# A change to a kernel

A Trainium2 kernel in raw Bass. Each change is traced through the code before it is run; then its result is given, and at the end why.

## The inputs

From the reference program:

~~~python
D_MODEL = 1024
BATCH = 1
SEQ = 256
DEPTH = 1
DEC_BATCH = 8
DEC_SEQ = 1
PAST_LEN = 2048
PAGE_SIZE = 128
SSD_HEADS = 16
SSD_HEADDIM = 64
SSD_D = SSD_HEADS * SSD_HEADDIM
SSD_GROUPS = 2
D_STATE = 128
CONV_W = 4
CONV_DIM = SSD_D + 2 * SSD_GROUPS * D_STATE
SSD_CHUNK = 64
HG_HEADS = 8
HG_DK = 128
HG_DV = 128
HG_D = HG_HEADS * HG_DV
HG_CHUNK = 32
D_MIX = SSD_D + HG_D
IN_SPLITS = (SSD_D, CONV_DIM, SSD_HEADS, HG_HEADS * HG_DK, HG_HEADS * HG_DK, HG_D, HG_D)
IN_COLS = sum(IN_SPLITS)
N_EGROUPS = 4
EXPERTS_PER_GROUP = 4
N_EXPERTS = N_EGROUPS * EXPERTS_PER_GROUP
EXPERT_FF = 512
TOP_K = 2
PLE_DIM = 256
EPS = 1e-6
kernel_name = 'hybrid_ssd_hgrn2_hmoe_decode_step'
~~~

The reference program's inputs, by name, type and shape:

~~~text
x_prompt: float32 [1, 256, 1024]
x_sample: float32 [8, 1, 1024]
state_ssm: float32 [1, 8, 16, 64, 128]
state_conv: float32 [1, 8, 3, 1536]
state_hgrn: float32 [1, 8, 8, 128, 128]
p_prompt: float32 [1, 1, 256, 256]
p_sample: float32 [1, 8, 1, 256]
norm_mix_w: float32 [1, 1024]
w_in: float32 [1, 1024, 6672]
conv_w: float32 [1, 4, 1536]
conv_b: float32 [1, 1536]
dt_bias: float32 [1, 16]
a_log: float32 [1, 16]
d_skip: float32 [1, 16]
ssd_norm_w: float32 [1, 1024]
lb_logits: float32 [2, 1024]
hg_norm_w: float32 [1, 1024]
w_out: float32 [1, 2048, 1024]
norm_ffn_w: float32 [1, 1024]
w_router_group: float32 [1, 1024, 4]
b_router_group: float32 [1, 4]
w_router_expert: float32 [1, 1024, 16]
b_router_expert: float32 [1, 4, 4]
w_exp_gate: float32 [1, 16, 1024, 512]
w_exp_up: float32 [1, 16, 1024, 512]
w_exp_down: float32 [1, 16, 512, 1024]
norm_ple_w: float32 [1, 1024]
w_ple_gate: float32 [1, 1024, 1024]
w_ple_proj: float32 [1, 256, 1024]
final_norm_w: float32 [1024]
~~~

## The kernel

This version passes the check below. Parts that the changes do not touch are left out, as marked.

~~~python
from contextlib import ExitStack
import concourse.bass as bass
import numpy as np
from concourse import mybir
ALU = mybir.AluOpType
ACT = mybir.ActivationFunctionType
AX = mybir.AxisListType
F32 = mybir.dt.float32
P = 128
D = 1024
NP_, NS = 256, 8
T = NP_ + NS
KT = D // P
H, HD, N = 16, 64, 128
G = 2
# ... lines 16 to 18 left out
HH, DK, DV = 8, 128, 128
E, EG, EPG, FF = 16, 4, 4, 512
# ... lines 21 to 24 left out
ARENA = 43400
# ... lines 26 to 28 left out
P_X, P_Q, P_F, P_V, P_Z, P_G = 0, 12, 20, 28, 36, 44
NPROJ = 52
# ... lines 31 to 33 left out
K_IOTA = K_W4 + 4
K_TOK = K_IOTA + 384
K_EPS = K_TOK + 3
K_N = K_EPS + 1
R_CW, R_CB, R_SN, R_HN, R_MIX, R_FFN, R_PLE, R_FIN, R_LB = 0, 48, 60, 68, 76, 84, 92, 100, 108
# ... lines 39 to 59 left out
        self.at = {}
    def add(self, *name):
        self.at[name] = len(self.at)
    def __getitem__(self, name):
        return self.at[name if isinstance(name, tuple) else (name,)]
class ExpertSems:
    def __init__(self, sem, k):
        def pair(name):
# ... lines 68 to 74 left out
        self.rows, self.sent = pair("rows"), pair("sent")
def make_jobs():
    a, v = JobList(), JobList()
    for ft in range(KT):
# ... lines 79 to 86 left out
    for tt in range(2):
# ... lines 88 to 91 left out
    for g in range(G):
# ... lines 93 to 97 left out
    for n in range(P_F - 4, P_V + 4):
        a.add("proj", n)
# ... lines 100 to 103 left out
    for i in range(2):
        a.add("st", i)
    for n in range(P_V + 4, P_V + 8):
        a.add("proj", n)
    for tt in range(2):
# ... lines 109 to 112 left out
    for h in range(HH):
        for tt in range(2):
            for b in range(2):
                v.add("lv", h, tt, b)
        v.add("off", h)
        if h:
            v.add("os", h - 1)
# ... lines 120 to 130 stand in the diff
    for c in range(KT):
        v.add("mix", c)
    a.add("norm", 1)
    v.add("rt")
    for tt in range(3):
# ... lines 136 to 139 left out
    for ft in range(KT):
        v.add("yt", ft)
# ... lines 142 to 148 left out
    for tt in range(3):
# ... lines 150 to 152 left out
def build(nc, ins, outs, consts):
    ja, jv = make_jobs()
    ds = bass.ds
    def dram(name, shape):
        return nc.dram_tensor(name, shape, F32, kind="Internal").ap()
    bc_rows = dram("bc_rows", (NS, 2 * G * N))
    v_rows = dram("v_rows", (NS, HH * DV))
# ... lines 160 to 166 left out
    with ctx:
        def sb(name, shape):
            return ctx.enter_context(nc.sbuf_tensor(name, shape, F32))
        def sem(name):
            return ctx.enter_context(nc.semaphore(name))
        K = sb("K", [P, K_N])
# ... lines 173 to 180 left out
        arena = sb("arena", [P, ARENA])
        used = [0]
        def carve(*shape, at=None):
            if at is not None:
                used[0] = at
            n = int(np.prod(shape))
            v = arena[:, used[0]:used[0] + n]
            used[0] += n
            assert used[0] <= ARENA, used[0]
            if len(shape) == 1:
                return v
            names = "abcd"[:len(shape)]
            return v.rearrange(f"p ({' '.join(names)}) -> p {' '.join(names)}",
                               **{c: s for c, s in zip(names, shape)})
        PR = carve(NPROJ, T)
        W = carve(2, 4096)
        smalls = carve(900)
        early = used[0]
        CV = carve(CT, T)
        vtok = carve(2, D)
        temp = used[0]
        slot0 = early + 2 * KT * T
        xdt = carve(2, D)
        xw = carve(2, D)
        btok = carve(2, G * N)
        CBm = carve(G, 384)
# ... lines 207 to 216 stand in the diff
        drow = carve(P)
        crow = carve(CONV)
        convu = carve(CT, NS, 3)
        assert used[0] <= decode
        AM = carve(2, H, P, at=P_Z * T)
        rows_a = vtok[:, :, :].rearrange("p a b -> p (a b)")
        tail, bcs = rows_a[:, 0:CONV], rows_a[0:NS, CONV:CONV + 2 * G * N]
# ... lines 224 to 230 stand in the diff
        klt = carve(2, 2, P)
        assert used[0] <= decode
        KL = [carve(2, NP_, at=KT * T), carve(2, NP_)]
        assert used[0] <= P_Q * T
        stage_h = carve(HH, DV, at=early)
        vb = carve(2, HH * DV)
        assert used[0] <= early + CT * T
        vss = stage_h[0:NS, :, :].rearrange("p a b -> p (a b)")
        KK = sq
        ysq, osq, ms = PR[:, P_Z:P_Z + 8], PR[:, P_V:P_V + 8], PR[:, P_Q:P_Q + 8]
        htok = carve(3, D, at=early)
        EW = [carve(3, 4096, at=slot0), carve(3, 4096, at=0)]
        xg = carve(2, D)
        xgT = carve(2, KT, P)
        sil = carve(2, FF)
        act = carve(2, FF)
# ... lines 247 to 253 stand in the diff
        slot1 = carve(3, E)
        pairs = carve(3, 2, D, at=0)
        acc = carve(3, D)
        WP = carve(2, 4096, at=slot0)
        wpp = carve(2, D)
        ptok = carve(3, PLE)
        assert used[0] <= slot0 + 12288
        pT = carve(2, T, at=12288)
# ... lines 262 to 264 left out
        def small(*shape):
# ... lines 266 to 268 left out
            assert sm[0] <= 900
# ... lines 270 to 284 left out
        av = small(3, H)
        wdec = small(2, H)
        ea = small(H)
        DX = small(NS, KT)
        EX = small(NS, KT)
        xds = small(NS, KT)
        yss = small(NS, KT)
# ... lines 292 to 303 left out
        row_of = ctx.enter_context(nc.sbuf_tensor("rows", [P, 2, 3 * E], mybir.dt.uint32))
        most = ctx.enter_context(nc.sbuf_tensor("most", [P, 1], mybir.dt.int32))
        dtx = sq[0:NS, 0:4, :].rearrange("p a b -> p (a b)")[:, 0:D]
        eax = sq[0:NS, 4:8, :].rearrange("p a b -> p (a b)")[:, 0:D]
        bank = [ctx.enter_context(nc.psum_tensor(f"bank{i}", [P, 512], F32)) for i in range(8)]
        a_full, a_took = sem("a_full"), sem("a_took")
        v_full, v_took = sem("v_full"), sem("v_took")
# ... lines 311 to 317 stand in the diff
        sq_done, norm_done = sem("sq_done"), sem("norm_done")
        dve, o_dve = sem("dve"), sem("o_dve")
# ... lines 320 to 324 left out
        am_ready = sem("am_ready")
        xw_ready = sem("xw_ready")
# ... lines 327 to 334 stand in the diff
        hg_sig, hg_fk = sem("hg_sig"), sem("hg_fk")
        drow_ready = sem("drow_ready")
        mixers_done = sem("mixers_done")
        lb_exp, lb_in = sem("lb_exp"), sem("lb_in")
        qk_ready, kl_ready = sem("qk_ready"), sem("kl_ready")
        at_ready = sem("at_ready")
        vs_out, vb_in = sem("vs_out"), [sem("vb_in0"), sem("vb_in1")]
# ... lines 342 to 344 left out
        y_raw, gate_silu, sq_m, sd_m, mixed = (sem("y_raw"), sem("gate_silu"), sem("sq_m"), sem("sd_m"),
                                               sem("mixed"))
# ... lines 347 to 358 left out
        def _(eng):
            eng.dma_start(K[:, :], consts).then_inc(ld_k, 16)
            for i, (t0, n) in enumerate(TOK):
                src = ins["x_prompt"][0, t0:t0 + n] if i < 2 else ins["x_sample"][:, 0]
                eng.dma_start(xtok[0:n, i], src).then_inc(ld_x[i], 16)
            starts = ([C_X + 512 * g for g in range(3)] + [C_Q + 512 * g for g in range(6)] +
                      [C_Z + 512 * g for g in range(2)] + [C_Q + 3 * D + 512 * g for g in range(2)])
            for g, c in enumerate(starts):
                if g >= 2:
                    eng.wait_ge(a_full, ja["proj", 4 * g - 5] + 1)
                eng.dma_start(W[:, g % 2].rearrange("p (k c) -> p k c", k=KT), w_in[:, :, c:c + 512]
                              ).then_inc(w_slot[g % 2], 16)
            def w_out_group(g):
                if g < 2:
                    eng.wait_ge(a_full, ja["proj", 4 * (11 + g) + 3] + 1)
# ... lines 374 to 388 left out
            def ple_weights(done):
                eng.dma_start(ptok[:, 0:2], ins["p_prompt"][0, 0].rearrange("(t p) c -> p t c", p=P)).then_inc(done, 16)
                eng.dma_start(ptok[0:NS, 2], ins["p_sample"][0, :, 0]).then_inc(done, 16)
# ... lines 392 to 396 left out
            eng.wait_ge(a_took, ja["sth", HH - 1] + 1)
# ... lines 398 to 428 left out
            for k in range(TOP_K):
                r = pair_rows[k * T:(k + 1) * T]
                eng.dma_start(pairs[:, 0:2, k], r[0:NP_].rearrange("(t p) d -> p t d", p=P)).then_inc(pair_in, 16)
                eng.dma_start(pairs[0:NS, 2, k], r[NP_:T]).then_inc(pair_in, 16)
            for tt, (t0, n) in enumerate(TOK):
                eng.wait_ge(a_took, ja["out", tt, 1] + 1)
                dst = outs[0][0, t0:t0 + n] if tt < 2 else outs[1][:, 0]
                eng.dma_start(dst, ostage[0:n, tt]).then_inc(o_store, 16)
# ... lines 437 to 451 stand in the diff
            eng.dma_start(dtb, ins["dt_bias"][0:1].to_broadcast([P, H])).then_inc(ld_s, 16)
            eng.dma_start(alog, ins["a_log"][0:1].to_broadcast([P, H])).then_inc(ld_s, 16)
            eng.dma_start(wr[:, :, 0:4], ins["w_router_group"][0].rearrange("(k p) c -> p k c", p=P)).then_inc(ld_r, 16)
            eng.dma_start(wr[:, :, 4:20], ins["w_router_expert"][0].rearrange("(k p) c -> p k c", p=P)).then_inc(ld_r, 16)
            eng.dma_start(rb[:, 0:4], ins["b_router_group"][0:1].to_broadcast([P, 4])).then_inc(ld_r, 16)
            eng.dma_start(rb[:, 4:20], ins["b_router_expert"][0:1].rearrange("o g e -> o (g e)").to_broadcast([P, E])
                          ).then_inc(ld_r, 16)
# ... lines 459 to 473 stand in the diff
            eng.wait_ge(bcs_out, 16)
            for b in range(2):
                bc_load(b)
            eng.wait_ge(a_took, ja["tail", 2] + 1)
            eng.dma_start(outs[3][0, 0], tail[0:3]).then_inc(tail_out, 16)
            eng.dma_start(outs[6][0, :, 2], tail[3:11]).then_inc(tail_out, 16)
            for b in range(NS):
# ... lines 481 to 487 stand in the diff
            def s2_store(b):
                eng.wait_ge(s2_new, HH * (b + 1))
# ... lines 490 to 495 stand in the diff
            eng.dma_start(outs[2][0, 0].rearrange("h p n -> (h p) n").rearrange("(f q) n -> q f n", q=P),
                          stage).then_inc(st_out, 16)
            eng.wait_ge(a_took, ja["vs", 1] + 1)
            eng.dma_start(v_rows, vss).then_inc(vs_out, 16)
            eng.wait_ge(vs_out, 16)
            for b in range(2):
                vb_load(b)
            for b in range(NS):
                s2_store(b)
                if b + 2 < NS:
# ... lines 506 to 509 left out
            eng.wait_ge(a_took, ja["sth", HH - 1] + 1)
            eng.dma_start(outs[4][0, 0].rearrange("h k v -> k h v"), stage_h).then_inc(store, 16)
            n_store += 1
            eng.wait_ge(store, 16 * n_store)
# ... lines 514 to 520 stand in the diff
            for p in range(2):
                eng.memset(xg[:, p], 0.0).then_inc(xg_clear, 1)
            def gather(m, t, base):
# ... lines 524 to 526 left out
                eng.indirect_dma_start(
                    out=xg[:, p], out_offset=None, in_=h_rows,
                    in_offset=bass.IndirectOffsetOnAxis(ap=row_of[:, 0, base + t:base + t + 1], axis=0),
                    bounds_check=T - 1, oob_is_err=False).then_inc(m.rows[p], 16)
# ... lines 531 to 558 left out
        def _(eng):
            mm = nc.tensor.matmul
# ... lines 561 to 563 left out
            def open_a(*name):
                n = ja[name]
# ... lines 566 to 572 left out
            def norm_part(k, c):
                ps = open_a("norm", k) if c == 0 else bank[ja["norm", k] % 4]
                eng.wait_ge(sq_done, k * KT + c + 1)
                last = mm(ps[:, 0:T], ones, sq[:, c], start=(c == 0), stop=(c == KT - 1))
                if c == KT - 1:
                    last.then_inc(a_full, 1)
            eng.wait_ge(ld_k, 16)
            for ft in range(KT):
                ps = open_a("xT", ft)
                for i, (t0, n) in enumerate(TOK):
                    if ft == 0:
# ... lines 584 to 599 stand in the diff
                ps = bank[(n_bank + j) % 4]
                for k in range(KT):
                    last = mm(ps[:, 0:T], w[:, k, j * P:(j + 1) * P], hT[:, k], start=(k == 0), stop=(k == KT - 1))
                last.then_inc(a_full, 1)
            def proj_group(g):
                eng.wait_ge(w_slot[g % 2], 16 * (g // 2 + 1))
                for j in range(4):
                    if g == 0 and j == 0:
                        eng.wait_ge(norm_done, KT)
                    n = ja["proj", 4 * g]
                    proj_tile(g % 2, j, n, n)
# ... lines 611 to 614 left out
            for i, (t0, n) in enumerate(TOK):
                for k in range(KT):
                    last = mm(ps[0:n, H * i:H * i + H], hT[:, k, t0:t0 + n], wdt[:, k], start=(k == 0), stop=(k == KT - 1))
# ... lines 618 to 632 left out
            last.then_inc(a_full, 1)
# ... lines 634 to 644 left out
            after = K[:, K_AFTER:K_AFTER + P]
            mm(ps[:, 0:H], after, av[:, 0], start=True, stop=False)
            mm(ps[:, 0:H], ones, av[:, 1], start=False, stop=True)
            mm(ps[:, H:2 * H], after, av[:, 1], start=True, stop=True).then_inc(a_full, 1)
            for i in range(3):
# ... lines 650 to 652 left out
                last.then_inc(a_full, 1)
# ... lines 654 to 666 left out
            def diff(h):
                ps = open_a("diff", h)
                eng.wait_ge(am_ready, 2)
# ... lines 670 to 673 left out
                mm(ps[:, NP_:384], AM[:, 1, h], causal, start=True, stop=True, skip_group_check=True).then_inc(a_full, 1)
# ... lines 675 to 690 left out
            for i in range(2):
# ... lines 692 to 697 left out
                last.then_inc(a_full, 1)
            proj_group(8)
            eng.wait_ge(a_took, ja["proj", P_V + 7] + 1)
            for tt in range(2):
                for half in range(2):
# ... lines 703 to 706 left out
                    last.then_inc(a_full, 1)
            for half in range(2):
# ... lines 709 to 711 left out
                last.then_inc(a_full, 1)
            def levels(h):
                qk, hl = QK[h // 2 % 2], h % 2
# ... lines 715 to 728 left out
                mm(ps[:, 0:P], qk[:, hl, 7, 0:P], qk[:, hl, 7, P:NP_], start=True, stop=True).then_inc(v_full, 1)
# ... lines 730 to 735 left out
            def head_out(h):
                hl = h % 2
                hc = slice(h * P, (h + 1) * P)
                ps = open_a("klt", h)
                eng.wait_ge(kl_ready, h // 2 + 1)
                for tt in range(2):
                    last = nc.tensor.transpose(ps[:, tt * P:(tt + 1) * P], KL[h // 2 % 2][:, hl, tt * P:(tt + 1) * P], ident)
                last.then_inc(a_full, 1)
                ps = open_a("o", h)
                eng.wait_ge(at_ready, 2 * (h + 1))
                eng.wait_ge(v_took, jv["off", h] + 1)
                mm(ps[:, 0:NP_], vtok[:, 0, hc], AT[:, hl, 0:NP_], start=True, stop=False, skip_group_check=True)
                mm(ps[:, P:NP_], vtok[:, 1, hc], AT[:, hl, NP_:384], start=False, stop=True, skip_group_check=True
                   ).then_inc(a_full, 1)
                ps = open_a("sth", h)
                eng.wait_ge(a_took, ja["klt", h] + 1)
                for tt in range(2):
                    last = mm(ps[:, 0:DV], klt[:, hl, tt], vtok[:, tt, hc], start=(tt == 0), stop=(tt == 1))
                last.then_inc(a_full, 1)
            for h in range(HH):
# ... lines 756 to 758 left out
                if h == Y_NORM_AT:
                    for g in range(G):
                        ps = open_a("yn", g)
                        eng.wait_ge(sq_m, 1)
                        for j in range(4):
                            last = mm(ps[:, 0:T], ones, ysq[:, 4 * g + j], start=(j == 0), stop=(j == 3))
                        last.then_inc(a_full, 1)
                g = 9 + h // 2
# ... lines 767 to 775 stand in the diff
                s = (13 + g) % 2
                if 0 in ks:
# ... lines 778 to 783 left out
                for k in ks:
                    if c == 0 and k >= KT:
                        eng.wait_ge(mixed, k + 1)
                    x = PR[:, k] if k < KT else PR[:, P_F + k - KT]
                    last = mm(ps[:, 0:T], w[:, k, (c % 2) * P:(c % 2) * P + P], x, start=(k == 0), stop=(k == 15))
# ... lines 789 to 792 left out
            for h in range(HH):
                ps = open_a("on", h)
                eng.wait_ge(sq_m, 2 + h // 4)
                mm(ps[:, 0:T], ones, osq[:, h], start=True, stop=True).then_inc(a_full, 1)
            for c in range(4):
                mix(c, range(KT, 16))
            for c in range(4, KT):
                mix(c, range(16))
                norm_part(1, c - 4)
            for c in range(4, KT):
                norm_part(1, c)
# ... lines 804 to 806 left out
            for i, (t0, n) in enumerate(TOK):
                for k in range(KT):
                    last = mm(ps[0:n, 20 * i:20 * i + 20], hT[:, k, t0:t0 + n], wr[:, k], start=(k == 0), stop=(k == KT - 1))
            last.then_inc(v_full, 1)
            for i, (t0, n) in enumerate(TOK):
                for half in range(2):
# ... lines 813 to 815 left out
                    last.then_inc(a_full, 1)
            eng.wait_ge(mt_ready, 3)
            ps = open_v("cnt")
            for i in range(4):
                c = slice(E * i, E * i + E)
                for k in range(min(i + 1, 3)):
                    last = mm(ps[:, c], ones if k < i else K[:, K_CAUSAL:K_CAUSAL + P], Mt[:, k],
                              start=(k == 0), stop=(k == min(i, 2)))
            last.then_inc(v_full, 1)
            def table(ps, turns, ready, used_, done):
# ... lines 826 to 832 stand in the diff
                wg = EW[p][:, 0].rearrange("p (k c) -> p k c", k=KT)
                eng.wait_ge(m.x_took, t * 2 + 2)
# ... lines 835 to 837 left out
                for k in range(KT):
                    last = mm(bank[p][:, :], xgT[:, p, k], wg[:, k], start=(k == 0), stop=(k == KT - 1))
                last.then_inc(m.g_full, 1)
            def turn_rows(m, t, h, p):
                eng.wait_ge(m.rows[p], h * 16 + 16)
# ... lines 843 to 847 left out
            def up(m, t, h, p, wait=True):
# ... lines 849 to 852 left out
                for k in range(KT):
                    last = mm(bank[4 + p][:, :], xgT[:, p, k], wu[:, k], start=(k == 0), stop=(k == KT - 1))
# ... lines 855 to 907 left out
            eng.wait_ge(a_took, ja["ht", 2, 1] + 1)
# ... lines 909 to 926 left out
            for c in range(2):
# ... lines 928 to 930 left out
                last.then_inc(a_full, 1)
            eng.wait_ge(norm_done, 3 * KT)
            for c in range(KT):
                w = WP[:, c // 4].rearrange("p (k c) -> p k c", k=KT)
                ps = open_a("pg", c)
                for k in range(KT):
                    last = mm(ps[:, 0:T], w[:, k, (c % 4) * P:(c % 4 + 1) * P], hT[:, k], start=(k == 0), stop=(k == KT - 1))
                last.then_inc(a_full, 1)
                ps = open_v("pp", c)
                eng.wait_ge(a_took, ja["pT", 1] + 1)
                for k in range(2):
                    last = mm(ps[:, 0:T], wpp[:, k, c * P:(c + 1) * P], pT[:, k], start=(k == 0), stop=(k == 1))
                last.then_inc(v_full, 1)
                if c > 4:
                    norm_part(3, c - 5)
            for c in range(3, KT):
                norm_part(3, c)
            eng.wait_ge(norm_done, 4 * KT)
            for i, (t0, n) in enumerate(TOK):
                for half in range(2):
# ... lines 951 to 953 left out
                    last.then_inc(a_full, 1)
        @block.scalar
        def _(eng):
            activation = nc.scalar.activation
            def full(*name):
# ... lines 959 to 964 stand in the diff
                eng.wait_ge(sem_, count)
                activation(sq[:, c], xT[:, c], ACT.Square).then_inc(sq_done, 1)
            eng.wait_ge(ld_k, 16)
            for ft in range(KT):
                ps = full("xT", ft)[:, 0:T]
                activation(sq[:, ft], ps, ACT.Square).then_inc(sq_done, 1)
                activation(xT[:, ft], ps, ACT.Copy).then_inc(a_took, 1)
# ... lines 972 to 976 left out
            def proj(n, func=ACT.Copy):
                activation(PR[:, n], full("proj", n)[:, 0:T], func).then_inc(a_took, 1)
            def conv_silu(c):
                eng.wait_ge(conv_done, c + 1)
                activation(CV[:, c], CV[:, c], ACT.Silu).then_inc(silu_done, 1)
            for n in range(CT):
                proj(n)
# ... lines 984 to 992 left out
            activation(ea[0:NS], av[0:NS, 2], ACT.Exp).then_inc(ea_ready, 1)
            for n in range(P_Q, P_Q + 4):
                proj(n)
            activation(btok[:, :, :].rearrange("p a b -> p (a b)"), full("btok")[:, :], ACT.Copy).then_inc(a_took, 1)
            activation(wdec[:, :, :].rearrange("p a b -> p (a b)"), full("w")[:, 0:2 * H], ACT.Exp).then_inc(a_took, 1)
            for i in range(3):
                activation(tail[0:11, i * 512:(i + 1) * 512], full("tail", i)[0:11, :], ACT.Copy).then_inc(a_took, 1)
            def f_gates(h):
                ps = full("proj", P_F + h)[:, 0:T]
                activation(KK[:, h], ps, ACT.Sigmoid, scale=-1.0).then_inc(hg_sig, 1)
                activation(PR[:, P_F + h], ps, ACT.Sigmoid).then_inc(a_took, 1)
            eng.wait_ge(v_full, jv["dts"] + 1)
            for b in range(NS):
                for n in (P_Q + 4 + 2 * b, P_Q + 5 + 2 * b):
                    if P_F <= n < P_V:
                        f_gates(n - P_F)
                    else:
                        proj(n)
                if b == 0:
                    eng.wait_ge(xds_ready, 1)
                if b >= 2:
                    eng.wait_ge(s1_new, KT * (b - 1))
                eng.wait_ge(bcb_in[b % 2], 16 * (b // 2 + 1))
                for f in range(KT):
                    activation(U1[:, b % 2, f], BCb[:, b % 2, (f // 4) * N:(f // 4 + 1) * N], ACT.Copy,
# ... lines 1018 to 1022 left out
            for i in range(2):
                activation(stage[:, 4 * i:4 * i + 4].rearrange("p a b -> p (a b)"), full("st", i)[:, :],
                           ACT.Copy).then_inc(a_took, 1)
            for n in range(P_V + 4, P_V + 8):
                proj(n)
            eng.wait_ge(tail_out, 32)
            eng.wait_ge(bcs_out, 16)
            for tt in range(2):
                for half in range(2):
                    activation(vtok[:, tt, 512 * half:512 * half + 512], full("vtok", tt, half)[:, :],
                               ACT.Copy).then_inc(a_took, 1)
            eng.wait_ge(v_took, jv["y", KT - 1] + 1)
            for half in range(2):
                activation(vss[:, 512 * half:512 * half + 512], full("vs", half)[0:NS, :], ACT.Copy).then_inc(a_took, 1)
            def decode_kv(b):
                eng.wait_ge(vb_in[b % 2], 16 * (b // 2 + 1))
# ... lines 1039 to 1048 stand in the diff
                    for g in range(G):
                        activation(rstd[:, g], full("yn", g)[:, 0:T], ACT.Ln, scale=1.0 / (SD // G), bias=eps
# ... lines 1051 to 1067 stand in the diff
            for h in range(HH):
                activation(ms[:, h], full("on", h)[:, 0:T], ACT.Ln, scale=1.0 / DV, bias=eps).then_inc(a_took, 1)
            eng.wait_ge(a_took, ja["on", HH - 1] + 1)
            for i in range(2):
# ... lines 1072 to 1075 left out
            def turned_rows(m, t, p):
                for half in range(2):
                    eng.wait_ge(m.x_full, t * 2 + (half + 1))
                    activation(xgT[:, p, 4 * half:4 * half + 4].rearrange("p k c -> p (k c)"), bank[2 + half][:, :],
                               ACT.Copy).then_inc(m.x_took, 1)
            def silu(m, t, p, wait=True):
# ... lines 1082 to 1084 left out
                activation(sil[:, p], bank[p][:, :], ACT.Silu).then_inc(m.g_took, 1)
            def turned_act(m, t, p):
                eng.wait_ge(m.t_full, t + 1)
                activation(actT[:, p].rearrange("p k c -> p (k c)"), bank[p][:, :], ACT.Copy).then_inc(m.t_took, 1)
# ... lines 1089 to 1105 left out
            for i, (t0, n) in enumerate(TOK):
                for half in range(2):
                    activation(htok[0:n, i, 512 * half:512 * half + 512], full("ht", i, half)[0:n, :],
                               ACT.Copy).then_inc(a_took, 1)
                eng.wait_ge(a_took, ja["ht", i, 1] + 1)
# ... lines 1111 to 1124 left out
            for c in range(2):
                activation(pT[:, c], full("pT", c)[:, 0:T], ACT.Copy).then_inc(a_took, 1)
# ... lines 1127 to 1135 left out
            for i, (t0, n) in enumerate(TOK):
                for half in range(2):
                    activation(ostage[0:n, i, 512 * half:512 * half + 512], full("out", i, half)[0:n, :],
                               ACT.Copy).then_inc(a_took, 1)
        @block.vector
        def _(eng):
            own = {dve: 0, o_dve: 0}
            def link(ins_, chain=dve):
                own[chain] += 1
                ins_.then_inc(chain, 1)
                eng.wait_ge(chain, own[chain])
            def full(*name):
                n = jv[name]
                eng.wait_ge(v_full, n + 1)
                return bank[4 + n % 4]
            def took(*name):
                eng.wait_ge(v_took, jv[name] + 1)
            def tt(out, a, b, op=ALU.mult):
                return nc.vector.tensor_tensor(out, a, b, op)
# ... lines 1155 to 1162 left out
            def spread(x, n):
                rows = x.shape[0]
                return x.rearrange("p (h o) -> p h o", o=1).to_broadcast([rows, x.shape[1], n])
            def norm(k, row):
                eng.wait_ge(a_took, ja["norm", k] + 1)
# ... lines 1168 to 1174 stand in the diff
            nc.vector.tensor_copy(prm[:, R_N:R_N + KT], full("prmD")[:, 0:KT]).then_inc(v_took, 1)
            nc.vector.tensor_copy(convu.rearrange("p c b k -> p (c b k)"), full("cst")[:, 0:288]).then_inc(v_took, 1)
            took("cst")
            l0, l1 = prm[:, R_LB:R_LB + HH], prm[:, R_LB + HH:R_LB + 2 * HH]
# ... lines 1179 to 1181 left out
            norm(0, R_MIX)
# ... lines 1183 to 1187 left out
            for c in range(CT):
                eng.wait_ge(a_took, ja["proj", c] + 1)
                raw, out = PR[:, c], CV[:, c]
                link(ts(out, raw, col(R_CW + 3 * CT + c), ALU.mult, col(R_CB + c), ALU.add))
                old = convu[:, c].rearrange("p b k -> p k b")
                for k in range(3):
                    s = 3 - k
                    stt(out[:, s:NP_], raw[:, 0:NP_ - s], col(R_CW + k * CT + c), out[:, s:NP_], ALU.mult, ALU.add)
                    last = stt(out[:, NP_:T], old[:, k], col(R_CW + k * CT + c), out[:, NP_:T], ALU.mult, ALU.add)
# ... lines 1197 to 1203 left out
            tt(dtr[0:NS, 2], ps[0:NS, 2 * H:3 * H], dtb[0:NS], ALU.add).then_inc(v_took, 1)
# ... lines 1205 to 1218 left out
            stt(av, dtv, -1.0, aneg.rearrange("p (o h) -> p o h", o=1).to_broadcast([P, 3, H]),
                ALU.mult, ALU.mult).then_inc(dt_ready, 1)
            eng.wait_ge(dt_ready, 1)
            nc.vector.tensor_copy(dtx.rearrange("p (h q) -> p h q", q=HD), spread(dtv[0:NS, 2], HD)).then_inc(dtx_ready, 1)
            eng.wait_ge(ea_ready, 1)
# ... lines 1224 to 1231 stand in the diff
                       spread(dtv[:, i, 8 * half:8 * half + 8], HD)).then_inc(v_took, 1)
            nc.vector.tensor_copy(bcs, full("bcs")[0:NS, :]).then_inc(v_took, 1)
            for g in range(G):
                tt(CBm[:, g], full("cb", g)[:, 0:384], K[:, K_CAUSAL:K_CAUSAL + 384]).then_inc(v_took, 1)
# ... lines 1236 to 1239 left out
            tt(xds, CV[:, 0:KT, NP_:T].rearrange("p f b -> p b f"), DX).then_inc(xds_ready, 1)
            eng.wait_ge(a_took, ja["w"] + 1)
# ... lines 1242 to 1259 stand in the diff
                    prm[:, R_N:R_N + KT].rearrange("p (o f) -> p o f", o=1).to_broadcast([P, NS, KT])))
            eng.wait_ge(a_took, ja["tail", 2] + 1)
            link(tt(PR[:, 0:KT, NP_:T].rearrange("p f b -> p b f"), yss, DX, ALU.add))
            def forget(h):
# ... lines 1264 to 1266 left out
                ts(PR[:, P_F + h], PR[:, P_F + h], oml[:, h:h + 1], ALU.mult, lb[:, h:h + 1], ALU.add).then_inc(hg_fk, 1)
            def halves(x, s):
                y = x.rearrange("p h (n w s) -> p h n w s", w=2, s=s)
# ... lines 1270 to 1287 stand in the diff
                    Rl, Rr = halves(R, s)
                    Ll, Lr = halves(L, s)
                    ol, orr = halves(qk[:, :, a], s)
                    tt(ol, kl, Ll).then_inc(qk_ready, 1)
                    if a:
                        eng.wait_ge(dve, own[dve])
                    own[dve] += 1
                    tt(Ll, Ll, last_of(Rr, s)).then_inc(dve, 1)
                    tt(orr, qr, Rr).then_inc(qk_ready, 1)
                    eng.wait_ge(dve, own[dve])
# ... lines 1298 to 1311 stand in the diff
                    ).then_inc(v_took, 1)
            for h in range(H):
                eng.wait_ge(a_took, ja["diff", h] + 1)
# ... lines 1315 to 1318 left out
            eng.wait_ge(a_full, ja["st", 1] + 1)
            eng.wait_ge(st_out, 16)
            tree(1)
            def mask(h, i, b):
# ... lines 1323 to 1325 left out
                tt(LVt[:, i, 4 * b:4 * b + 4].rearrange("p a b -> p (a b)"), full("lv", h, i, b)[:, :],
                   K[:, K_LM + 512 * b:K_LM + 512 * b + 512]).then_inc(v_took, 1)
# ... lines 1328 to 1331 left out
            y = PR[:, 0:KT]
            o = PR[:, P_F:P_F + HH]
            for h in range(HH):
# ... lines 1335 to 1337 left out
                if h >= 2:
                    eng.wait_ge(a_full, ja["o", h - 2] + 1)
# ... lines 1340 to 1343 left out
                if h:
                    nc.vector.tensor_copy(o[:, :, NP_ + h - 1], full("os", h - 1)[:, 0:HH]).then_inc(v_took, 1)
                eng.wait_ge(s2_in[h % 2], 16 * (h // 2 + 1))
                for k in range(HH):
                    eng.wait_ge(u2_ready, h * HH + k + 1)
                    st = S2[:, h % 2, k]
# ... lines 1350 to 1356 stand in the diff
                if h == HH - 1:
                    eng.wait_ge(sd_m, 1)
                    eng.wait_ge(y_raw, 1)
                    for f in range(KT):
                        stt(y[:, f], y[:, f], col(R_SN + f), rstd[:, f // 4], ALU.mult, ALU.mult).then_inc(mixed, 1)
            nc.vector.tensor_copy(o[:, :, T - 1], full("os", HH - 1)[:, 0:HH]).then_inc(v_took, 1)
            for h in range(HH):
                if h % 4 == 0:
                    eng.wait_ge(sq_m, 2 + h // 4)
                    eng.wait_ge(a_took, ja["proj", P_G + KT - 1] + 1)
                last = stt(o[:, h], o[:, h], col(R_HN + h), PR[:, P_G + h], ALU.mult, ALU.mult)
# ... lines 1368 to 1374 left out
            norm(1, R_FFN)
# ... lines 1376 to 1385 left out
            w4 = K[:, K_W4:K_W4 + 4].rearrange("p (o e) -> p o e", o=1).to_broadcast([P, 3, 4])
# ... lines 1387 to 1392 left out
            nc.vector.tensor_copy(rt[0:NS, 2], ps[0:NS, 40:60]).then_inc(v_took, 1)
# ... lines 1394 to 1432 left out
            tokid = K[:, K_TOK:K_TOK + 3]
            nc.vector.tensor_copy(rv[:, :, :, 0], spread(tokid, E))
            link(nc.vector.tensor_copy(rv[:, :, :, 1], gates[:, :, :]))
            nc.vector.memset(rv[:, :, :, 3], 1.0)
            link(stt(rs[:, 17], rs[:, 15], float(T), bc(tokid), ALU.mult, ALU.add))
            link(nc.vector.tensor_copy(rv[:, :, :, 2].rearrange("p t (g e) -> p t g e", g=EG),
# ... lines 1439 to 1442 left out
            nc.vector.tensor_reduce(most[:, :], ps[:, 3 * E:4 * E], AX.X, ALU.max).then_inc(v_took, 1)
            took("cnt")
# ... lines 1445 to 1453 stand in the diff
                return nc.vector.tensor_copy(tabf[:, first:first + turns].rearrange("p t c -> p (t c)"),
                                             ps[:, 0:4 * turns])
            def row_numbers(turns, first, chain):
                f = tabf[:, first:first + turns]
                link(ts(f[:, :, 3], f[:, :, 3], -FAR, ALU.mult, FAR, ALU.add), chain)
                link(tt(row_of[:, 0, first:first + turns], f[:, :, 0], f[:, :, 3], ALU.add), chain)
                return tt(row_of[:, 1, first:first + turns], f[:, :, 2], f[:, :, 3], ALU.add)
# ... lines 1461 to 1505 left out
            for ft in range(KT):
                tt(xT[:, ft], xT[:, ft], full("yt", ft)[:, 0:T], ALU.add).then_inc(v_took, 1)
            norm(2, R_PLE)
            for c in range(KT):
                ps = full("pp", c)
                eng.wait_ge(a_took, ja["pg", c] + 1)
# ... lines 1512 to 1520 left out
def kernel(**inputs):
# ... lines 1522 to 1524 left out
    arrays, ins = {}, {}
    for name in _INS:
        x = np.ascontiguousarray(inputs[name])
        arrays[f"in_{name}"] = x
        ins[name] = nc.dram_tensor(f"in_{name}", x.shape, mybir.dt.from_np(x.dtype), kind="ExternalInput").ap()
# ... lines 1530 to 1535 left out
~~~

## The check

Each version is built for the chip and then run in the instruction-level simulator with its race detector on. The run must end, and the outputs must be finite and agree with the reference within bounds. A version can fail by a data race, a semaphore race, a deadlock, NaN or inf, wrong values, a read of memory that it has not written, or a refusal by the build. The simulator fills memory that was never written with NaN and refuses most reads of bytes that still belong to an earlier tile.

## Change 1, to the kernel above

~~~diff
--- before.py
+++ after.py
@@ -120,11 +120,13 @@
         if h == Y_NORM_AT:
             for g in range(G):
                 a.add("yn", g)
-        for n in range(2):
-            a.add("proj", P_Z + 2 * h + n)
-        a.add("o", h)
-        a.add("klt", h)
-        a.add("sth", h)
+        a.add("proj", P_Z + 2 * h)
+        if h:
+            for name in ("klt", "o", "sth"):
+                a.add(name, h - 1)
+        a.add("proj", P_Z + 2 * h + 1)
+    for name in ("klt", "o", "sth"):
+        a.add(name, HH - 1)
     v.add("os", HH - 1)
     for h in range(HH):
         a.add("on", h)
@@ -207,10 +209,9 @@
         EM = carve(4, 384)
         stage = carve(KT, P)
         decode = used[0]
-        S1 = carve(2, KT, N)
         BCb = carve(2, 2 * G * N)
         U1 = carve(2, KT, N)
-        S2 = carve(2, HH, DV)
+        S1 = carve(4, KT, N)
         assert used[0] <= ARENA
         xtok = carve(3, D, at=temp)
         prow = carve(P)
@@ -224,7 +225,8 @@
         QK = [carve(2, 8, NP_, at=decode)]
         R = carve(2, NP_)
         L = carve(2, NP_)
-        assert used[0] <= decode + 5120
+        S2 = carve(2, HH, DV, at=decode + 5120)
+        assert used[0] <= ARENA
         QK.append(carve(2, 8, NP_, at=temp))
         LVt = carve(2, 8, P)
         AT = carve(2, 384)
@@ -247,7 +249,7 @@
         actT = carve(2, 4, P)
         ys = carve(2, D)
         assert used[0] <= early
-        OH = carve(2, 3, P, at=slot0 + 12288)
+        OH = carve(4, 3, P, at=slot0 + 12288)
         rv = carve(3, E, 4)
         tabf = carve(3 * E, 4)
         Mt = carve(3, E)
@@ -311,7 +313,7 @@
         ld_k = sem("ld_k")
         ld_x = [sem(f"ld_x{i}") for i in range(3)]
         tail_out, st_out = sem("tail_out"), sem("st_out")
-        ld_p = sem("ld_p")
+        ld_p, ld_prm = sem("ld_p"), sem("ld_prm")
         ld_s = sem("ld_s")
         ld_r = sem("ld_r")
         w_slot = [sem("w_slot0"), sem("w_slot1")]
@@ -327,8 +329,8 @@
         dtx_ready = sem("dtx_ready")
         m_ready = sem("m_ready")
         bcs_out, bcb_in = sem("bcs_out"), [sem("bcb_in0"), sem("bcb_in1")]
-        s1_in = [sem("s1_in0"), sem("s1_in1")]
-        s1_new, s1_out = sem("s1_new"), [sem("s1_out0"), sem("s1_out1")]
+        s1_in = [sem(f"s1_in{i}") for i in range(4)]
+        s1_new, s1_out = sem("s1_new"), [sem(f"s1_out{i}") for i in range(4)]
         xds_ready = sem("xds_ready")
         u1_ready, u1_used = sem("u1_ready"), sem("u1_used")
         store = sem("store")
@@ -437,15 +439,6 @@
             eng.wait_ge(o_store, 48)
         @block.gpsimd
         def _(eng):
-            for r, name, rows in ((R_CW, "conv_w", 48), (R_CB, "conv_b", 12), (R_SN, "ssd_norm_w", 8),
-                                  (R_HN, "hg_norm_w", 8), (R_MIX, "norm_mix_w", 8), (R_FFN, "norm_ffn_w", 8),
-                                  (R_PLE, "norm_ple_w", 8)):
-                src = ins[name][0]
-                src = (src.rearrange("k (c p) -> (k c) p", p=P) if name == "conv_w"
-                       else src.rearrange("(c p) -> c p", p=P))
-                eng.dma_start(prow[r:r + rows], src).then_inc(ld_p, 16)
-            eng.dma_start(prow[R_FIN:R_FIN + 8], ins["final_norm_w"].rearrange("(c p) -> c p", p=P)).then_inc(ld_p, 16)
-            eng.dma_start(prow[R_LB:R_LB + 16], ins["lb_logits"].rearrange("r (c p) -> (r c) p", p=P)).then_inc(ld_p, 16)
             eng.dma_start(dpair[0:KT], ins["d_skip"][0].rearrange("(f h) -> f h", h=2)).then_inc(ld_p, 16)
             eng.dma_start(crow[0:24], ins["state_conv"][0].rearrange("b k c -> (b k) c")).then_inc(ld_p, 16)
             eng.dma_start(wdt, w_in[:, :, C_DT:C_DT + H]).then_inc(ld_s, 16)
@@ -459,15 +452,15 @@
             eng.dma_start(outs[6][0, :, 0:2], ins["state_conv"][0, :, 1:3]).then_inc(store, 16)
             n_store = 1
             def s1_load(b):
-                eng.dma_start(S1[:, b % 2], ins["state_ssm"][0, b].rearrange("h p n -> (h p) n")
-                              .rearrange("(f q) n -> q f n", q=P)).then_inc(s1_in[b % 2], 16)
+                eng.dma_start(S1[:, b % 4], ins["state_ssm"][0, b].rearrange("h p n -> (h p) n")
+                              .rearrange("(f q) n -> q f n", q=P)).then_inc(s1_in[b % 4], 16)
             def s1_store(b):
                 eng.wait_ge(s1_new, KT * (b + 1))
                 eng.dma_start(outs[5][0, b].rearrange("h p n -> (h p) n").rearrange("(f q) n -> q f n", q=P),
-                              S1[:, b % 2]).then_inc(s1_out[b % 2], 16)
+                              S1[:, b % 4]).then_inc(s1_out[b % 4], 16)
             def bc_load(b):
                 eng.dma_start(BCb[:, b % 2], bc_rows[b:b + 1].to_broadcast([P, 2 * G * N])).then_inc(bcb_in[b % 2], 16)
-            for b in range(2):
+            for b in range(4):
                 s1_load(b)
             eng.wait_ge(v_took, jv["bcs"] + 1)
             eng.dma_start(bc_rows, bcs[:, :]).then_inc(bcs_out, 16)
@@ -481,7 +474,8 @@
                 s1_store(b)
                 if b + 2 < NS:
                     bc_load(b + 2)
-                    eng.wait_ge(s1_out[b % 2], 16 * (b // 2 + 1))
+                if 2 <= b < NS - 2:
+                    eng.wait_ge(s1_out[b - 2], 16)
                     s1_load(b + 2)
             def s2_load(b):
                 eng.dma_start(S2[:, b % 2], ins["state_hgrn"][0, b].rearrange("h k v -> k h v")).then_inc(s2_in[b % 2], 16)
@@ -490,6 +484,8 @@
                 eng.dma_start(outs[7][0, b].rearrange("h k v -> k h v"), S2[:, b % 2]).then_inc(s2_out[b % 2], 16)
             def vb_load(b):
                 eng.dma_start(vb[:, b % 2], v_rows[b:b + 1].to_broadcast([P, HH * DV])).then_inc(vb_in[b % 2], 16)
+            for p in range(4):
+                eng.wait_ge(s1_out[p], 16 * 2)
             for b in range(2):
                 s2_load(b)
             eng.wait_ge(a_took, ja["st", 1] + 1)
@@ -514,7 +510,6 @@
             eng.wait_ge(tail_out, 32)
             eng.wait_ge(st_out, 16)
             for p in range(2):
-                eng.wait_ge(s1_out[p], 16 * 4)
                 eng.wait_ge(s2_out[p], 16 * 4)
             eng.memset(chips[:, 0:1], 0.0).then_inc(mixers_done, 1)
             eng.wait_ge(v_full, jv["mix", KT - 1] + 1)
@@ -584,16 +579,17 @@
                         eng.wait_ge(ld_x[i], 16)
                     last = nc.tensor.transpose(ps[:, t0:t0 + n], xtok[0:n, i, ft * P:(ft + 1) * P], ident[0:n, 0:n])
                 last.then_inc(a_full, 1)
-            for ft in range(KT):
-                norm_part(0, ft)
-            eng.wait_ge(ld_p, 16 * 11)
+            eng.wait_ge(ld_prm, 16 * 9)
             nc.tensor.transpose(open_v("prm")[:, 0:R_N], prow[0:R_N], ident[0:R_N, 0:R_N]).then_inc(v_full, 1)
             eng.wait_ge(drow_ready, 1)
             nc.tensor.transpose(open_v("prmD")[:, 0:KT], drow[0:KT], ident[0:KT, 0:KT]).then_inc(v_full, 1)
             ps = open_v("cst")
+            eng.wait_ge(ld_p, 32)
             for c in range(CT):
                 last = nc.tensor.transpose(ps[:, 24 * c:24 * c + 24], crow[0:24, c * P:(c + 1) * P], ident[0:24, 0:24])
             last.then_inc(v_full, 1)
+            for ft in range(KT):
+                norm_part(0, ft)
             def proj_tile(slot, j, first, n_bank):
                 w = W[:, slot].rearrange("p (k c) -> p k c", k=KT)
                 bank_a(first + j)
@@ -767,9 +763,12 @@
                 if h % 2 == 0:
                     eng.wait_ge(w_slot[g % 2], 16 * (g // 2 + 1))
                 for j in range(2):
-                    n = ja["proj", P_Z + 2 * h + j] - 2 * (h % 2) - j
-                    proj_tile(g % 2, 2 * (h % 2) + j, n, n)
-                head_out(h)
+                    if j and h:
+                        head_out(h - 1)
+                    jw = 2 * (h % 2) + j
+                    n = ja["proj", P_Z + 2 * h + j] - jw
+                    proj_tile(g % 2, jw, n, n)
+            head_out(HH - 1)
             decode_out(HH - 1)
             def mix(c, ks):
                 g = c // 2
@@ -826,7 +825,7 @@
                 for t in range(turns):
                     eng.wait_ge(ready, t + 1)
                     for i in range(3):
-                        last = mm(ps[:, 4 * t:4 * t + 4], OH[:, t % 2, i], rv[:, i, t % E], start=(i == 0), stop=(i == 2))
+                        last = mm(ps[:, 4 * t:4 * t + 4], OH[:, t % 4, i], rv[:, i, t % E], start=(i == 0), stop=(i == 2))
                     last.then_inc(used_ if t < turns - 1 else done, 1)
             table(open_v("tab"), E, oh_ready, oh_used, v_full)
             def gate(m, t, h, p, wait=True):
@@ -959,6 +958,15 @@
                 n = ja[name]
                 eng.wait_ge(a_full, n + 1)
                 return bank[n % 4]
+            for r, name, rows in ((R_CW, "conv_w", 48), (R_CB, "conv_b", 12), (R_SN, "ssd_norm_w", 8),
+                                  (R_HN, "hg_norm_w", 8), (R_MIX, "norm_mix_w", 8), (R_FFN, "norm_ffn_w", 8),
+                                  (R_PLE, "norm_ple_w", 8)):
+                src = ins[name][0]
+                src = (src.rearrange("k (c p) -> (k c) p", p=P) if name == "conv_w"
+                       else src.rearrange("(c p) -> c p", p=P))
+                eng.dma_start(prow[r:r + rows], src).then_inc(ld_prm, 16)
+            eng.dma_start(prow[R_FIN:R_FIN + 8], ins["final_norm_w"].rearrange("(c p) -> c p", p=P)).then_inc(ld_prm, 16)
+            eng.dma_start(prow[R_LB:R_LB + 16], ins["lb_logits"].rearrange("r (c p) -> (r c) p", p=P)).then_inc(ld_prm, 16)
             def root(k):
                 activation(rstd[:, 1], full("norm", k)[:, 0:T], ACT.Sqrt, scale=1.0 / D, bias=eps).then_inc(a_took, 1)
             def square(c, sem_, count):
@@ -1039,10 +1047,18 @@
                 for h in range(HH):
                     x = vb[:, b % 2, h * DV:(h + 1) * DV]
                     activation(x, x, ACT.Copy, scale=KK[:, h, NP_ + b:NP_ + b + 1]).then_inc(u2_ready, 1)
+            def head_take(h):
+                hl = h % 2
+                if h == 0:
+                    eng.wait_ge(st_out, 16)
+                activation(klt[:, hl].rearrange("p a b -> p (a b)"), full("klt", h)[:, 0:NP_], ACT.Copy).then_inc(a_took, 1)
+                activation(PR[:, P_F + h, 0:NP_], full("o", h)[:, 0:NP_], ACT.Copy).then_inc(a_took, 1)
+                if h == 0:
+                    eng.wait_ge(vs_out, 16)
+                activation(stage_h[:, h], full("sth", h)[:, 0:DV], ACT.Copy).then_inc(a_took, 1)
             eng.wait_ge(hg_fk, 2 * HH)
             decode_kv(0)
             for h in range(HH):
-                hl = h % 2
                 if h == Y_NORM_AT:
                     eng.wait_ge(y_raw, 1)
                     activation(ysq, PR[:, 0:KT], ACT.Square).then_inc(sq_m, 1)
@@ -1051,17 +1067,13 @@
                                    ).then_inc(a_took, 1)
                     eng.wait_ge(a_took, ja["yn", 1] + 1)
                     activation(rstd[:, :, :], rstd[:, :, :], ACT.Exp, scale=-0.5).then_inc(sd_m, 1)
-                for j in range(2):
-                    proj(P_Z + 2 * h + j, ACT.Silu)
-                if h == 0:
-                    eng.wait_ge(st_out, 16)
-                activation(klt[:, hl].rearrange("p a b -> p (a b)"), full("klt", h)[:, 0:NP_], ACT.Copy).then_inc(a_took, 1)
-                activation(PR[:, P_F + h, 0:NP_], full("o", h)[:, 0:NP_], ACT.Copy).then_inc(a_took, 1)
-                if h == 0:
-                    eng.wait_ge(vs_out, 16)
-                activation(stage_h[:, h], full("sth", h)[:, 0:DV], ACT.Copy).then_inc(a_took, 1)
+                proj(P_Z + 2 * h, ACT.Silu)
+                if h:
+                    head_take(h - 1)
+                proj(P_Z + 2 * h + 1, ACT.Silu)
                 if h < HH - 1:
                     decode_kv(h + 1)
+            head_take(HH - 1)
             eng.wait_ge(v_took, jv["os", HH - 1] + 1)
             for i in range(2):
                 activation(osq[:, 4 * i:4 * i + 4], PR[:, P_F + 4 * i:P_F + 4 * i + 4], ACT.Square).then_inc(sq_m, 1)
@@ -1168,7 +1180,7 @@
                 link(nc.vector.reciprocal(rstd[:, 0], rstd[:, 1]))
                 for ft in range(KT):
                     stt(hT[:, ft], xT[:, ft], col(row + ft), rstd[:, 0], ALU.mult, ALU.mult).then_inc(norm_done, 1)
-            eng.wait_ge(ld_p, 16 * 11)
+            eng.wait_ge(ld_p, 32)
             nc.vector.tensor_copy(drow[0:KT].rearrange("f (h p) -> f h p", h=2), spread(dpair[0:KT], HD)
                                   ).then_inc(drow_ready, 1)
             nc.vector.tensor_copy(prm[:, 0:R_N], full("prm")[:, 0:R_N]).then_inc(v_took, 1)
@@ -1224,8 +1236,6 @@
             nc.vector.tensor_copy(eax.rearrange("p (h q) -> p h q", q=HD), spread(ea[0:NS], HD)).then_inc(dtx_ready, 1)
             after = K[:, K_AFTER:K_AFTER + P].rearrange("p (o s) -> p o s", o=1).to_broadcast([P, H, P])
             for i in range(2):
-                tt(AM[:, i], after, spread(av[:, i], P)).then_inc(am_ready, 1)
-            for i in range(2):
                 for half in range(2):
                     tt(xdt[:, i, 512 * half:512 * half + 512].rearrange("p (h q) -> p h q", q=HD),
                        full("xs", i, half)[:, :].rearrange("p (h q) -> p h q", q=HD),
@@ -1242,18 +1252,20 @@
             for i in range(2):
                 tt(xw[:, i].rearrange("p (h q) -> p h q", q=HD), xdt[:, i].rearrange("p (h q) -> p h q", q=HD),
                    spread(wdec[:, i], HD)).then_inc(xw_ready, 1)
+            for i in range(2):
+                tt(AM[:, i], after, spread(av[:, i], P)).then_inc(am_ready, 1)
             for b in range(NS):
                 s = b % 2
-                eng.wait_ge(s1_in[s], 16 * (b // 2 + 1))
+                eng.wait_ge(s1_in[b % 4], 16 * (b // 4 + 1))
                 eng.wait_ge(bcb_in[s], 16 * (b // 2 + 1))
                 for f in range(KT):
                     eng.wait_ge(u1_ready, b * KT + f + 1)
-                    st = S1[:, s, f]
+                    st = S1[:, b % 4, f]
                     stt(st, st, EX[:, b, f:f + 1], U1[:, s, f], ALU.mult, ALU.add).then_inc(u1_used, 1)
                 for f in range(KT):
                     eng.wait_ge(u1_used, b * KT + f + 1)
                     nc.vector.tensor_tensor_reduce(
-                        U1[:, s, f], S1[:, s, f], BCb[:, s, (G + f // 4) * N:(G + f // 4 + 1) * N], 1.0, 0.0,
+                        U1[:, s, f], S1[:, b % 4, f], BCb[:, s, (G + f // 4) * N:(G + f // 4 + 1) * N], 1.0, 0.0,
                         ALU.mult, ALU.add, yss[:, b, f:f + 1]).then_inc(s1_new, 1)
             eng.wait_ge(s1_new, NS * KT)
             link(tt(DX, CV[:, 0:KT, NP_:T].rearrange("p f b -> p b f"),
@@ -1270,18 +1282,18 @@
                 return y[:, :, :, 0], y[:, :, :, 1]
             def last_of(x, s):
                 return x[:, :, :, s - 1:s].to_broadcast([P, 2, NP_ // (2 * s), s])
-            def tree(pair):
+            def tree(pair, first=0, stop=8):
                 h = slice(2 * pair, 2 * pair + 2)
                 f2 = PR[:, P_F + 2 * pair:P_F + 2 * pair + 2, 0:NP_]
                 q2 = PR[:, P_Q + 2 * pair:P_Q + 2 * pair + 2, 0:NP_]
                 k2 = KK[:, h, 0:NP_]
                 qk = QK[pair % 2]
-                if pair >= 2:
+                if pair >= 2 and first == 0:
                     eng.wait_ge(v_full, jv["off", 2 * pair - 3] + 1)
-                    eng.wait_ge(a_full, ja["klt", 2 * pair - 3] + 1)
-                nc.vector.tensor_copy(R, f2)
-                link(nc.vector.memset(L, 1.0))
-                for a in range(8):
+                if first == 0:
+                    nc.vector.tensor_copy(R, f2)
+                    link(nc.vector.memset(L, 1.0))
+                for a in range(first, stop):
                     s = 2 ** a
                     ql, qr = halves(q2, s)
                     kl, kr = halves(k2, s)
@@ -1298,14 +1310,17 @@
                     if a < 7:
                         own[dve] += 1
                         tt(Rr, Rr, last_of(Rl, s)).then_inc(dve, 1)
-                tt(KL[pair % 2], k2, L).then_inc(kl_ready, 1)
+                if stop == 8:
+                    if pair >= 2:
+                        eng.wait_ge(a_full, ja["klt", 2 * pair - 3] + 1)
+                    tt(KL[pair % 2], k2, L).then_inc(kl_ready, 1)
             for h in range(HH):
                 eng.wait_ge(hg_sig, h + 1)
                 eng.wait_ge(a_took, ja["proj", P_F + h] + 1)
                 forget(h)
             eng.wait_ge(hg_fk, 2 * HH)
-            for s in range(2):
-                eng.wait_ge(s1_out[s], 16 * 4)
+            for s in range(4):
+                eng.wait_ge(s1_out[s], 16 * 2)
             tree(0)
             def y_take(f):
                 stt(PR[:, f, 0:NP_], CV[:, f, 0:NP_], col(R_N + f), full("y", f)[:, 0:NP_], ALU.mult, ALU.add
@@ -1350,7 +1365,9 @@
                     stt(st, st, PR[:, P_F + k, NP_ + h:NP_ + h + 1], vb[:, h % 2, k * DV:(k + 1) * DV],
                         ALU.mult, ALU.add).then_inc(s2_new, 1)
                 if h % 2 and h < HH - 3:
-                    tree(h // 2 + 2)
+                    tree(h // 2 + 2, 0, 4)
+                elif h % 2 == 0 and 0 < h < HH - 2:
+                    tree(h // 2 + 1, 4, 8)
                 if h == Y_NORM_AT - 2:
                     eng.wait_ge(a_took, ja["proj", P_Z + KT - 1] + 1)
                     tt(y, y, PR[:, P_Z:P_Z + KT]).then_inc(y_raw, 1)
@@ -1445,9 +1462,9 @@
             def one_hots(turns, first, ready, used_):
                 for t in range(turns):
                     c = (first + t) // E
-                    if t >= 2:
-                        eng.wait_ge(used_, t - 1)
-                    tt(OH[:, t % 2], K[:, K_IOTA + P * c:K_IOTA + P * c + P].rearrange("p (o s) -> p o s", o=1)
+                    if t >= 4:
+                        eng.wait_ge(used_, t - 3)
+                    tt(OH[:, t % 4], K[:, K_IOTA + P * c:K_IOTA + P * c + P].rearrange("p (o s) -> p o s", o=1)
                        .to_broadcast([P, 3, P]),
                        slot1[:, :, t % E:t % E + 1].to_broadcast([P, 3, P]), ALU.is_equal).then_inc(ready, 1)
             def tables(ps, turns, first):
~~~

### Trace

1. Hunks in order.
 - make_jobs: `klt`, `o`, `sth` of head h-1 go between the two P_Z projections of h; head 7 comes last.
 - Arena: BCb, U1, then four S1 slots; S2 is carved at `decode + 5120`.
 - `OH = carve(4, 3, P, at=slot0 + 12288)`; rv, tabf, Mt and slot1 are carved behind it.
 - Semaphores: `ld_prm`, four `s1_in`, four `s1_out`.
 - Pool: the prow loads go away, S1 uses b % 4, and the s1_out waits move ahead of s2_load.
 - PE: prm/prmD/cst come before norm 0; head_out lags one head; OH is indexed t % 4.
 - ACT: it issues the prow DMAs, and head_take lags one head.
 - DVE: ld_p 32, AM moved after xw, S1 b % 4, tree split 0-4 and 4-8, OH four deep.

2. Parameter loads. ACT issues 7 + 2 = 9 DMAs on `ld_prm`, and PE waits `16 * 9` before reading prow. Two DMAs (dpair, crow) remain on `ld_p`. DVE waits 32 before reading dpair, and PE now waits 32 before reading crow. Only full totals are awaited, which is the form the Trainium skill asks for with DMA completion counts. A DMA issued from ACT is legal. Moving norm 0 later blocks nothing: drow_ready needs only ld_p, and the squares come from the xT jobs. Closed.

3. AM order. Could `diff` precede something DVE needs before AM? DVE now passes xs, bcs, cb and `a_took` of `w` first. The `w` and `tail` matmuls are issued in the text before `def diff`, so they do not wait on AM. The exact cb lines are left out. DVE writes AM before its state loop, and xds_ready is still raised earlier. No cycle appears.

4. S1 ring. Pool loads 0..3 into slots 0..3. At b=2 it waits `s1_out[0]` 16 and loads 4; at b=5 it waits `s1_out[3]` 16 and loads 7. Store 4 raises s1_out[0] only after that first wait, so no wait has two possible sources. DVE waits `16 * (b // 4 + 1)`: 16 for b=3, 32 for b=4 and b=7. Each slot stores twice, matching the final `16 * 2`. BCb reuse still follows s1_new through s1_store. Closed.

5. Layout in floats.
 - early = 52*264 + 8192 + 900 = 22820.
 - slot0 = 22820 + 4224 = 27044.
 - temp = 22820 + 12*264 + 2048 = 28036.
 - decode = 28036 + 2048 + 2048 + 512 + 768 + 1536 + 1024 = 35972.
 - BCb is 35972-36996, U1 36996-39044, S1 39044-43140.
 - QK[0] ends at 40068, R at 40580, L at 41092. S2[0] is 41092-42116, S2[1] 42116-43140.
 The end is 43140 against ARENA 43400, so 260 floats (1040 bytes per partition) are spare. S2 lies on S1 slots 2 and 3, but Pool waits all four `s1_out` before s2_load. QK, R and L lie on BCb, U1 and S1 slots 0 and 1; DVE has waited the last s1_new and all four s1_out before tree(0). These overlaps close.

6. Lagged heads. PE's list order for h=2 is proj 40, klt1, o1, sth1, proj 41, and ACT consumes the same order. For j=1, h=3: jw = 3, n = index - 3, and proj_tile adds 3 back, giving the listed bank. AT is freed by the `o, h - 2` wait, which PE now reaches in trip h-1, before DVE trip h ends. klt slot h % 2 is rewritten by ACT after it has taken sth(h-2). stage_h still waits vs_out. The first three lines of PE's head loop are left out; the v list (lv h, off h, os h-1) fits levels(h) before decode_out(h-1), and with that order no cycle arises.

7. Tree split. h=1 runs tree(2,0,4), h=2 tree(2,4,8), h=3 tree(3,0,4), h=4 tree(3,4,8). R and L carry over, with no other writer between. Pair 2's KL write waits klt(1), issued in PE trip 2 after work whose DVE inputs are complete. Pair 3 waits klt(3) in PE trip 4. levels(4) and levels(6) come after their trees. `o` replaces the forget gates of a head only after at_ready for that head, when its tree is done. Closed.

8. OH ring. `t >= 4` waits `used_` at t - 3: for t=4, the use of t=0 is counted. PE indexes t % 4 likewise. The indices are right.

9. OH growth. What now lies under the buffers carved after it? OH starts at 27044 + 12288 = 39332.
 - Before: OH ended at 40100 and slot1 at 40580, inside QK[0] and R, which no DMA reads.
 - Now: OH 39332-40868, rv 40868-41060, tabf 41060-41252, Mt 41252-41300, slot1 41300-41348.
 The arena holds this, but S2[0] begins at 41092. Most of tabf and all of Mt and slot1 therefore share bytes with S2[0].

10. Who orders Mt's write after S2[0]'s last reader? That reader is Pool's DMA in s2_store(6): `eng.dma_start(outs[7][0, b]..., S2[:, b % 2])`, issued after s2_new 56. No s2_load follows it into that slot. Its completion is awaited at `eng.wait_ge(s2_out[p], 16 * 4)`, just before Pool raises mixers_done. From the printed lines, DVE knows only that it produced s2_new; that starts the DMA and does not end it. The Trainium skill's DMA page says only the full completion increment shows the transfer has ended.

11. Could DVE learn of it indirectly? Mt must be complete before PE's `eng.wait_ge(mt_ready, 3)` and the cnt matmuls. The printed path to it is mix, norm 1 and rt, through PE, ACT and DVE; W's weights for `mix` groups 0 and 1 come from sync behind a_full. None of those printed lines needs s2_out. ACT's ht copies overwrite stage_h and so may wait mixers_done in left-out lines. They stand on PE between rt and cnt, so they could order tabf, which is written after cnt, but not Mt. DVE lines 1394 to 1432 are left out and could hold a wait. The previous layout gave those writes no need for one, and the diff adds none.

12. The new overlap therefore leaves a DVE write to Mt and the DMA read of S2[0] with no printed order. Typical timing would let the store end first, so values would likely stay right, but the detector judges ordering. The S1 ring, head lag and tree split hold. Forecast: a data race on arena columns 41252-41300 between s2_store(6) and the routing writes, unless an unseen DVE wait on mixers_done covers it.

Verdict before the run: it fails with a data race (chance of passing: 30 in 100).

### Result

The version failed with a data race.

~~~text
RaceCondition: Single-core race (core 0)
READ(arena) without proper synchronization with prior op WRITE(arena) which is Activation instruction #287, but this READ is only synchronized with Activation instructions through #286.
Prior Instruction I-3829 : ACT Activation wait:S[a_full]>=115 out=[dt.float32@arena_set+7128:[[43400, 128], [1, 256]]] in=[dt.float32@bank2_set:[[512, 128], [1, 256]], 0, 1, 0] func=ActivationFunctionType.Copy  update:S[a_took]++1
Current Instruction I-3834 : ACT Activation out=[dt.float32@arena_set+8448:[[43400, 128], [1, 1056]]] in=[dt.float32@arena_set+6336:[[43400, 128], [1, 1056]], 0, 1, 0] func=ActivationFunctionType.Square  update:S[sq_m]++1
~~~

## Trying a fix

The message's write starts at 7128 = 27 * 264: the `o` copy of head 7 into `PR[:, P_F + 7, 0:NP_]`. Its read, 6336 = 24 * 264 over 1056, is the second `osq` Square. It is ordered only behind ACT #286, likely the klt copy. The change lists `klt` before `o`, so PE's `sth` wait, `ja["klt", h] + 1`, no longer counts the `o` copy. Formerly it did, and the order reached ACT through PE, `os` and `v_took`. A direct `a_took` wait before the Squares restores it and counts every head copy; earlier `o` copies are covered by bank reuse. Step 10's Mt and slot1 overlap with S2[0] likewise has no printed order, so DVE must await `s2_out[0]` 64.

~~~diff
--- before.py
+++ after.py
@@ -1075,4 +1075,5 @@
                     decode_kv(h + 1)
             head_take(HH - 1)
+            eng.wait_ge(a_took, ja["sth", HH - 1] + 1)
             eng.wait_ge(v_took, jv["os", HH - 1] + 1)
             for i in range(2):
@@ -1390,4 +1391,5 @@
             for c in range(KT):
                 tt(xT[:, c], xT[:, c], full("mix", c)[:, 0:T], ALU.add).then_inc(v_took, 1)
+            eng.wait_ge(s2_out[0], 16 * 4)
             norm(1, R_FFN)
             def bc(x, n=4):
~~~

ACT waits for its own issued copies through sth 7 before squaring, so the `o` copy is complete and no new cycle arises. DVE waits for the fourth store from S2[0], which needs only earlier s2_new increments, before any routing write. Neither patch changes a job count or arena size. The remaining risk is another race in the left-out routing or expert lines, or in the enlarged OH region, that this first report hid. Chance of passing: 80 in 100.

The patched version passed the check.

The run confirms that both waits together pass; no chip ran them. The first hunk cures the reported race. The DVE hunk guesses at left-out lines and was not tested alone. "must await" is unproven. "needs only earlier s2_new increments" is false: Pool first passes `eng.wait_ge(vs_out, 16)`.

## Why change 1 failed

The deciding rule, that program order on one engine does not order a read after a write, is the message's. What protected these lines was PE's take wait before `sth`: with `o` added before `klt` it counted 115 takes, both copies included; with `klt` at 113 and `o` at 114 it counts 114. The repair waits for 116.

The Trainium skill's VectorE page reports a stale read between adjacent ScalarE instructions for an accumulator output used as the next op's `scale` operand. Here the `sth` copy and the first `Square` lie between, so whether a chip would be harmed is not settled (not run).

The trace in hindsight. The outcome was right by a wrong cause. Step 12 decided it, placing the race on "arena columns 41252-41300"; the message names an ACT write and an ACT read elsewhere. Its "head lag and tree split hold" is false for the head lag. Step 6 quoted the new order but never tested ACT's later read of `o`.

The sums in steps 5 and 9 recount correctly. The patched version keeps the overlap of Mt with S2[0] but adds a DVE wait on `s2_out[0]`, so its pass does not tell whether step 10's race existed. Step 11 rested on left-out lines and guessed at mixers_done. Step 6 also rested on left-out lines at PE's head loop.

To carry over. When jobs counted on one semaphore are reordered, recount every wait given as a job's index plus one, and list which completions it no longer covers, including same-engine readers that relied on it through other engines.
